# Retimed small-weight load and row broadcasts, and a reordered SiLU gate for the GLA branch

A Trainium2 kernel in Tile, reviewed for correctness before it was run.

## The reference

~~~python
import jax, jax.numpy as jnp
from jax import lax
import numpy as np
D_MODEL = 2048
BATCH = 1
SEQ = 256
DEPTH = 1
MEM_LEN = 256
EPS = 1e-6
GLA_HEADS = 4
GLA_DK = 128
GLA_DV = 256
GLA_WIDTH = GLA_HEADS * GLA_DV
GLA_KWIDTH = GLA_HEADS * GLA_DK
GLA_CHUNK = 64
GK_RANK = 16
GK_NORMALIZER = 16.0
FOX_HEADS = 8
FOX_DH = 64
FOX_WIDTH = FOX_HEADS * FOX_DH
FOX_BLOCK = 128
FORGET_BIAS_INIT = 3.0
MEM_HEADS = 4
MEM_DH = 128
MEM_WIDTH = MEM_HEADS * MEM_DH
N_BRANCH = 3
MIX_WIDTH = GLA_WIDTH + FOX_WIDTH + MEM_WIDTH
IN_SIZES = (
    GLA_KWIDTH, GLA_KWIDTH, GLA_WIDTH, GLA_WIDTH, GK_RANK,
    FOX_WIDTH, FOX_WIDTH, FOX_WIDTH, FOX_HEADS, FOX_WIDTH,
    MEM_WIDTH, MEM_WIDTH,
    N_BRANCH * D_MODEL,
)
IN_COLS = int(sum(IN_SIZES))
IN_OFFSETS = tuple(int(v) for v in np.cumsum(IN_SIZES)[:-1])
BRANCH_ROWS = (0, GLA_WIDTH, GLA_WIDTH + FOX_WIDTH, MIX_WIDTH)
kernel_name = "hybrid_gla_fox_mem_gated_merge"
def rmsnorm(x, gain):
    xf = x.astype(jnp.float32)
    out = xf * lax.rsqrt(jnp.mean(xf * xf, axis=-1, keepdims=True) + EPS)
    return (out * gain.astype(jnp.float32)).astype(x.dtype)
def gla_chunked(q, k, v, g):
    B, S, H, DK = q.shape
    DV = v.shape[-1]
    C = GLA_CHUNK
    N = S // C
    def to_chunks(t):
        return t.astype(jnp.float32).reshape(B, N, C, H, -1).transpose(1, 0, 3, 2, 4)
    qc, kc, vc, gc = to_chunks(q * (DK ** -0.5)), to_chunks(k), to_chunks(v), to_chunks(g)
    causal = jnp.tril(jnp.ones((C, C), dtype=bool))
    def step(state, inp):
        qi, ki, vi, gi = inp
        b = jnp.cumsum(gi, axis=2)
        o_inter = jnp.einsum('bhcd,bhde->bhce', qi * jnp.exp(b), state)
        diff = b[:, :, :, None, :] - b[:, :, None, :, :]
        decay = jnp.exp(jnp.where(causal[None, None, :, :, None], diff, -jnp.inf))
        scores = jnp.einsum('bhid,bhjd,bhijd->bhij', qi, ki, decay)
        o_intra = jnp.einsum('bhij,bhje->bhie', scores, vi)
        b_last = b[:, :, -1:, :]
        k_dec = ki * jnp.exp(b_last - b)
        state = state * jnp.exp(b_last[:, :, 0, :, None]) + jnp.einsum('bhcd,bhce->bhde', k_dec, vi)
        return state, o_inter + o_intra
    state0 = jnp.zeros((B, H, DK, DV), jnp.float32)
    _, outs = lax.scan(step, state0, (qc, kc, vc, gc))
    return outs.transpose(1, 0, 3, 2, 4).reshape(B, S, H, DV)
def forgetting_attention(q, k, v, log_f):
    B, S, H, Dh = q.shape
    nb = S // FOX_BLOCK
    c = jnp.cumsum(log_f, axis=1).transpose(0, 2, 1)
    kh = k.transpose(0, 2, 1, 3)
    vh = v.transpose(0, 2, 1, 3)
    q_blocks = q.transpose(0, 2, 1, 3).reshape(B, H, nb, FOX_BLOCK, Dh).transpose(2, 0, 1, 3, 4)
    cq_blocks = c.reshape(B, H, nb, FOX_BLOCK).transpose(2, 0, 1, 3)
    key_pos = jnp.arange(S)
    scale = Dh ** -0.5
    def block(args):
        qb, cqb, idx = args
        s = jnp.einsum('bhqd,bhkd->bhqk', qb, kh).astype(jnp.float32) * scale
        s = s + cqb[..., None] - c[:, :, None, :]
        q_pos = idx * FOX_BLOCK + jnp.arange(FOX_BLOCK)
        s = jnp.where(key_pos[None, :] <= q_pos[:, None], s, -jnp.inf)
        p = jax.nn.softmax(s, axis=-1)
        return jnp.einsum('bhqk,bhkd->bhqd', p.astype(vh.dtype), vh)
    out = lax.map(block, (q_blocks, cq_blocks, jnp.arange(nb)))
    return out.transpose(1, 0, 3, 2, 4).reshape(B, S, H, Dh)
def memory_attention(q, mem_k, mem_v):
    s = jnp.einsum('bqhd,bkhd->bhqk', q, mem_k).astype(jnp.float32) * (q.shape[-1] ** -0.5)
    p = jax.nn.softmax(s, axis=-1)
    return jnp.einsum('bhqk,bkhd->bqhd', p.astype(mem_v.dtype), mem_v)
def setup_inputs(seed: int = 0) -> dict:
    key = jax.random.key(seed)
    ks = jax.random.split(key, 16)
    f32 = jnp.float32
    x = jax.random.normal(ks[0], (BATCH, SEQ, D_MODEL), f32)
    mem = jax.random.normal(ks[1], (BATCH, MEM_LEN, D_MODEL), f32)
    norm_gain = 1.0 + 0.02 * jax.random.normal(ks[2], (DEPTH, D_MODEL), f32)
    w_in = jax.random.normal(ks[3], (DEPTH, D_MODEL, IN_COLS), f32) * D_MODEL ** -0.5
    w_gk_up = jax.random.normal(ks[4], (DEPTH, GK_RANK, GLA_KWIDTH), f32) * GK_RANK ** -0.5
    b_gk = 0.1 * jax.random.normal(ks[5], (DEPTH, GLA_KWIDTH), f32)
    gla_norm_gain = 1.0 + 0.02 * jax.random.normal(ks[6], (DEPTH, GLA_DV), f32)
    b_f = FORGET_BIAS_INIT + 0.1 * jax.random.normal(ks[7], (DEPTH, FOX_HEADS), f32)
    mem_norm_gain = 1.0 + 0.02 * jax.random.normal(ks[8], (DEPTH, D_MODEL), f32)
    w_mem_kv = jax.random.normal(ks[9], (DEPTH, D_MODEL, 2 * MEM_WIDTH), f32) * D_MODEL ** -0.5
    kb = jax.random.split(ks[10], 3)
    w_branch = jnp.concatenate([
        jax.random.normal(kb[0], (DEPTH, GLA_WIDTH, D_MODEL), f32) * GLA_WIDTH ** -0.5,
        jax.random.normal(kb[1], (DEPTH, FOX_WIDTH, D_MODEL), f32) * FOX_WIDTH ** -0.5,
        jax.random.normal(kb[2], (DEPTH, MEM_WIDTH, D_MODEL), f32) * MEM_WIDTH ** -0.5,
    ], axis=1)
    w_out = jax.random.normal(ks[11], (DEPTH, D_MODEL, D_MODEL), f32) * D_MODEL ** -0.5
    final_gain = 1.0 + 0.02 * jax.random.normal(ks[12], (D_MODEL,), f32)
    return {"x": x, "mem": mem, "norm_gain": norm_gain, "w_in": w_in, "w_gk_up": w_gk_up,
            "b_gk": b_gk, "gla_norm_gain": gla_norm_gain, "b_f": b_f,
            "mem_norm_gain": mem_norm_gain, "w_mem_kv": w_mem_kv, "w_branch": w_branch,
            "w_out": w_out, "final_gain": final_gain}
def reference(x, mem, norm_gain, w_in, w_gk_up, b_gk, gla_norm_gain, b_f,
              mem_norm_gain, w_mem_kv, w_branch, w_out, final_gain):
    B, S, D = x.shape
    M = mem.shape[1]
    for l in range(DEPTH):
        h = rmsnorm(x, norm_gain[l])
        z = h @ w_in[l]
        (gq, gk_, gv, ggate, gdown, fq, fk, fv, flogit, fgate,
         mq, mgate, merge) = jnp.split(z, IN_OFFSETS, axis=-1)
        gk_log = jax.nn.log_sigmoid((gdown @ w_gk_up[l] + b_gk[l]).astype(jnp.float32)) / GK_NORMALIZER
        o_a = gla_chunked(gq.reshape(B, S, GLA_HEADS, GLA_DK), gk_.reshape(B, S, GLA_HEADS, GLA_DK),
                          gv.reshape(B, S, GLA_HEADS, GLA_DV), gk_log.reshape(B, S, GLA_HEADS, GLA_DK))
        o_a = rmsnorm(o_a, gla_norm_gain[l]).reshape(B, S, GLA_WIDTH).astype(x.dtype)
        o_a = o_a * jax.nn.silu(ggate)
        log_f = jax.nn.log_sigmoid((flogit + b_f[l]).astype(jnp.float32))
        o_b = forgetting_attention(fq.reshape(B, S, FOX_HEADS, FOX_DH), fk.reshape(B, S, FOX_HEADS, FOX_DH),
                                   fv.reshape(B, S, FOX_HEADS, FOX_DH), log_f)
        o_b = o_b.reshape(B, S, FOX_WIDTH) * jax.nn.silu(fgate)
        mkv = rmsnorm(mem, mem_norm_gain[l]) @ w_mem_kv[l]
        mk, mv = jnp.split(mkv, 2, axis=-1)
        o_c = memory_attention(mq.reshape(B, S, MEM_HEADS, MEM_DH), mk.reshape(B, M, MEM_HEADS, MEM_DH),
                               mv.reshape(B, M, MEM_HEADS, MEM_DH))
        o_c = o_c.reshape(B, S, MEM_WIDTH) * jax.nn.silu(mgate)
        gates = jax.nn.sigmoid(merge.reshape(B, S, N_BRANCH, D))
        wb = w_branch[l]
        y = (gates[:, :, 0] * (o_a @ wb[BRANCH_ROWS[0]:BRANCH_ROWS[1]])
             + gates[:, :, 1] * (o_b @ wb[BRANCH_ROWS[1]:BRANCH_ROWS[2]])
             + gates[:, :, 2] * (o_c @ wb[BRANCH_ROWS[2]:BRANCH_ROWS[3]]))
        x = x + y @ w_out[l]
    return rmsnorm(x, final_gain)
_drawn_inputs = setup_inputs
def setup_inputs(seed=0):
    import zlib
    import numpy as np
    out = dict(_drawn_inputs(seed))
    spreads = {}
    factors = {'norm_gain': 4.143,
     'b_gk': 4.278,
     'gla_norm_gain': 32.192,
     'b_f': 64.0,
     'mem_norm_gain': 8.0,
     'final_gain': 8.414}
    for name, (base, spread) in spreads.items():
        noise = np.random.default_rng([zlib.crc32(name.encode()), seed]).standard_normal(out[name].shape)
        drawn = base * np.exp(spread * noise) if base else spread * noise
        out[name] = __import__('jax').numpy.asarray(drawn.astype(out[name].dtype))
    for name, factor in factors.items():
        out[name] = (out[name] * factor).astype(out[name].dtype)
    return out
~~~

## The kernel before

This version passed the check below.

Parts that the change does not touch are left out, as marked.

~~~python
import math
from contextlib import ExitStack
import numpy as np
import concourse.bass as bass
import concourse.tile as tile
from concourse import mybir
from concourse._compat import with_exitstack
F32 = mybir.dt.float32
F32R = mybir.dt.float32r
AF = mybir.ActivationFunctionType
ALU = mybir.AluOpType
AX = mybir.AxisListType
P = 128
S = 256
NT = S // P
D = 2048
KT = D // P
NB = 512
EPS = 1e-6
OFF = {}
_o = 0
for _n, _w in (
# ... lines 23 to 28 left out
IN_COLS = int(_o)
ORDER = [("in", OFF["gq"]), ("in", OFF["gk"]), ("in", OFF["gv"]), ("in", OFF["gv"] + NB),
# ... lines 31 to 37 left out
C_GAIN, C_MGAIN, C_BGK, C_GLAG, C_BF, C_N = 0, 16, 32, 36, 38, 39
QS = 128 ** -0.5
N_WARM = 7
STEPS = (32, 8, 2)
Q_OFF = (0, 96, 160)
Q_N = 192
BR_KT = (range(0, 8), range(8, 12), range(12, 16))
@with_exitstack
def body(ctx, tc, xT, memT, xn, memn, wall, wsm, wup, cst, fgain, out):
    nc = tc.nc
    MM = nc.tensor.matmul
    cpool = ctx.enter_context(tc.tile_pool(name="cpool", bufs=1))
    wpool = ctx.enter_context(tc.tile_pool(name="wpool", bufs=4))
    hpool = ctx.enter_context(tc.tile_pool(name="hpool", bufs=1))
    apool = ctx.enter_context(tc.tile_pool(name="apool", bufs=14))
    bpool = ctx.enter_context(tc.tile_pool(name="bpool", bufs=8))
    spool = ctx.enter_context(tc.tile_pool(name="spool", bufs=2))
    ps_acc = ctx.enter_context(tc.tile_pool(name="ps_acc", bufs=4, space=bass.MemoryType.PSUM))
    ps_att = ctx.enter_context(tc.tile_pool(name="ps_att", bufs=4, space=bass.MemoryType.PSUM))
# ... lines 57 to 61 left out
    def a4(shape, dt=F32):
        return apool.tile(shape, dt, tag="a4", name=nm("a"))
    def a2(shape, dt=F32):
        return bpool.tile(shape, dt, tag="a2", name=nm("b"))
    def acc():
        return ps_acc.tile([P, NB], F32, tag="acc", name=nm("acc"))
    def att():
        return ps_att.tile([P, NB], F32, tag="att", name=nm("att"))
    class Lane(list):
# ... lines 71 to 81 left out
        def drain(self):
# ... lines 83 to 86 left out
            self.skip = 0
    post, side, main = Lane(), Lane(), Lane()
    def gap(n):
        yield n
    def pull():
        post.pull()
        side.pull()
        main.pull()
    def split_w(src, hi, lo, cast=nc.scalar.copy):
        cast(hi, src)
        nc.vector.tensor_tensor(out=lo, in0=src, in1=hi.bitcast(F32), op=ALU.subtract)
    N_STREAM = len(ORDER) - 1
    raws, parts, last_w = {}, {}, {}
    done = [0, 0, 0]
    def whole(q):
        if q not in last_w:
            last_w[q] = tuple(hpool.tile([P, 4, NB], F32R, tag=f"{t}12_{q}", name=nm("last")) for t in "xm")
        return last_w[q]
    def w_load(upto):
        while done[0] <= min(upto, 4 * N_STREAM + 1):
            i, q = divmod(done[0], 4)
            raws[done[0]] = wpool.tile([P, 4, NB], F32, tag="raw", name=nm("raw"), bufs=3)
# ... lines 109 to 113 left out
    def w_cast(upto):
        while done[1] <= min(upto, 8 * N_STREAM + 3):
# ... lines 116 to 121 left out
            else:
                hi = wpool.tile([P, 2, NB], F32R, tag="hi", name=nm("hi"))
            if q < 4:
                lo = wpool.tile([P, 2, NB], F32R, tag="lo", name=nm("lo"))
# ... lines 126 to 133 left out
    def w_sub(upto):
        while done[2] <= min(upto, 8 * N_STREAM + 3):
# ... lines 136 to 140 left out
            else:
                lo = wpool.tile([P, 2, NB], F32R, tag="lo", name=nm("lo"))
# ... lines 143 to 184 left out
        for kt, hi, lo in w_kts(i, group // 2 or 1):
            held.append((kt, hi, lo))
            if len(held) < group:
                continue
            for c in range(4):
                if ps[c] is None:
                    ps[c] = bank()
                cs_ = slice(c * P, (c + 1) * P)
                for kt, hi, lo in held:
                    hk = h_of(h, kt)
                    MM(ps[c], lhsT=hi[:, cs_], rhs=hk.rearrange("p a s -> p (a s)"),
                       start=(kt == 0), stop=False, skip_group_check=True)
                    MM(ps[c][:, :S], lhsT=lo[:, cs_], rhs=hk[:, 0, :], start=False,
                       stop=(kt == KT - 1), skip_group_check=True)
                if group == 4:
                    pull()
                    if c % 2 == 0:
                        w_sub(8 * i + kt // 2 + 1 + c // 2)
                    if kt == KT - 1:
                        if c > 1:
                            add(c - 2)
                        if c:
                            copy(c - 1)
            if group < 4:
                pull()
            held = []
        rest = range(2, 4) if group == 4 else range(4)
        if group < 4:
            copy(0)
        def last():
            yield 1
            for c in rest:
                if c + 1 < 4:
                    copy(c + 1)
                add(c)
                yield 1
        post.append(last())
    def rsqrt(r, m4, n):
        p = spool.tile([P, n], F32, tag="nw_p", name=nm("nwp"))
        u = spool.tile([P, n], F32, tag="nw_u", name=nm("nwu"))
        nc.scalar.activation(p, m4, AF.Ln)
        nc.scalar.activation(p, p, AF.Exp, scale=-0.5)
        yield 3
        nc.vector.tensor_tensor(out=u, in0=p, in1=p, op=ALU.mult)
        nc.vector.scalar_tensor_tensor(out=u, in0=u, scalar=-1.0, in1=m4, op0=ALU.mult, op1=ALU.mult)
        nc.vector.scalar_tensor_tensor(out=r, in0=u, scalar=3.0, in1=p, op0=ALU.add, op1=ALU.mult)
    def rms_of(src, col, stage):
        ssq = spool.tile([P, NT, 2], F32, tag="ssq", name=nm("ssq"))
        for t in range(NT):
            held = []
            for c in range(2):
                raw = stage()
                nc.sync.dma_start(raw, src[:, t, c * 1024:(c + 1) * 1024])
                held.append(raw)
            yield 5
            for c in range(2):
                nc.scalar.activation(held[c], held[c], AF.Square, accum_out=ssq[:, t, c:c + 1])
                yield 1
        ms = spool.tile([P, NT], F32, tag="ms", name=nm("ms"))
        nc.vector.tensor_tensor(out=ms, in0=ssq[:, :, 0], in1=ssq[:, :, 1], op=ALU.add)
        nc.vector.tensor_scalar(ms, ms, 4.0 / D, 4 * EPS, ALU.mult, ALU.add)
        yield from rsqrt(col, ms, NT)
    def row_of(col, row):
        dg = a2([P, NT, P])
        for t in range(NT):
            nc.vector.tensor_scalar(dg[:, t, :], ident, col[:, t:t + 1], None, ALU.mult)
        yield 2
        ps = att()
        MM(ps[:, :S], lhsT=ones, rhs=dg.rearrange("p t s -> p (t s)"), start=True, stop=True)
        yield 1
        nc.scalar.copy(row, ps[:, :S])
        yield 1
    cs = cpool.tile([P, C_N], F32, name="cs")
    nc.scalar.dma_start(cs, cst)
    warm = cpool.tile([P, 1], F32, name="warm")
    nc.gpsimd.memset(warm, 1.0)
    nc.scalar.activation(warm, warm, AF.Ln)
    ident = cpool.tile([P, P], F32, name="ident")
    ones = cpool.tile([P, P], F32, name="ones")
    nc.vector.memset(ones, 1.0)
    nc.gpsimd.affine_select(out=ident, in_=ones, pattern=[[-1, P]],
                            compare_op=ALU.is_equal, fill=0.0, base=0,
                            channel_multiplier=1)
    warm_ps = att()
    for _ in range(N_WARM):
        MM(warm_ps[:, :P], lhsT=ones, rhs=ones, start=True, stop=True)
    x12, xraws = [], []
    def high_x(h, raw, k, gc):
        nc.scalar.activation(h[:, k, 0, :], raw, AF.Copy, scale=gc)
    def low_x(h, raw, k, gc):
        nc.vector.scalar_tensor_tensor(out=h[:, k, 1, :], in0=raw, scalar=gc,
                                       in1=h[:, k, 0, :].bitcast(F32), op0=ALU.mult, op1=ALU.subtract)
    def new_h(tag, g):
        return hpool.tile([P, 4, 2, S], F32R, tag=f"{tag}{g}", name=nm(tag))
    m12 = []
    def split_mem(g, raw):
        for k in range(5):
            if k < 4:
                high_x(m12[g], raw[:, k, :], k, cs[:, C_MGAIN + 4 * g + k:C_MGAIN + 4 * g + k + 1])
            if k:
                low_x(m12[g], raw[:, k - 1, :], k - 1, cs[:, C_MGAIN + 4 * g + k - 1:C_MGAIN + 4 * g + k])
            yield 2
    def load_mem():
        for g in range(4):
            m12.append(new_h("m12_", g))
            raw = a4([P, 4, S])
            nc.sync.dma_start(raw, memT[:, 4 * g:4 * g + 4, :])
            yield 3
            if g:
                yield from split_mem(g - 1, old)
            old = raw
        yield 1
        yield from split_mem(3, old)
    def first_piece(g, s, raw, hi, lo):
        if s == 0:
            xraws.append(a4([P, 4, S]))
            x12.append(new_h("x12_", g))
        step = 1 if g < 2 else 2
        for k in range(0, 2, step):
            ks = slice(2 * s + k, 2 * s + k + step)
            kts = slice(4 * g + ks.start, 4 * g + ks.stop)
            nc.sync.dma_start(xraws[g][:, ks, :], xT[:, kts, :])
            cut = (0, 256, NB) if kts.start == 0 else (0, NB)
            for a, b in zip(cut, cut[1:]):
                nc.sync.dma_start(raw[:, ks, a:b], wall[0, :, kts, a:b])
            for j in range(ks.start, ks.stop):
                kt = 4 * g + j
                high_x(x12[g], xraws[g][:, j, :], j, cs[:, C_GAIN + kt:C_GAIN + kt + 1])
                low_x(x12[g], xraws[g][:, j, :], j, cs[:, C_GAIN + kt:C_GAIN + kt + 1])
                for a, b in zip(cut, cut[1:]):
                    split_w(raw[:, j, a:b], hi[:, j - 2 * s, a:b], lo[:, j - 2 * s, a:b])
        if (g, s) == (1, 1):
            nc.sync.dma_start(wsr, wsm)
            nc.sync.dma_start(w3r, wup)
    zs = []
    wsr = cpool.tile([P, KT, 24], F32, name="wsr")
    w3r = a2([96, 512])
    w3 = cpool.tile([96, 512], F32R, name="w3")
    sm = cpool.tile([64, S], F32, name="sm")
    def small():
        for g in range(2):
            z0 = a4([P, 8, P], F32)
            nc.gpsimd.memset(z0, 0.0)
            ws = a4([P, 8, P], F32R)
            nc.gpsimd.tensor_copy(ws, z0)
            zs.append(ws)
        yield 3
        for g in range(2):
            ws, wr = zs[g], wsr[:, 8 * g:8 * g + 8, :]
            for (a, b, wdt) in ((0, 0, 16), (32, 16, 8)):
                nc.vector.tensor_copy(ws[:, :, a:a + wdt], wr[:, :, b:b + wdt])
                nc.vector.tensor_tensor(out=ws[:, :, 64 + a:64 + a + wdt], in0=wr[:, :, b:b + wdt],
                                        in1=ws[:, :, a:a + wdt].bitcast(F32), op=ALU.subtract)
            yield 3
        nc.scalar.copy(w3, w3r)
        nc.vector.tensor_tensor(out=w3[32:64], in0=w3r[32:64], in1=w3[32:64].bitcast(F32), op=ALU.subtract)
        sp = acc()
        for kts, n in ((range(0, 8), 3), (range(8, 12), 4), (range(12, 16), 1)):
            for kt in kts:
                MM(sp, lhsT=zs[kt // 8][:, kt % 8, :], rhs=h_of(x12, kt).rearrange("p a s -> p (a s)"),
                   start=(kt == 0), stop=(kt == KT - 1))
            yield n
        nc.scalar.copy(sm, sp[0:64, S:])
        nc.vector.tensor_tensor(out=sm, in0=sp[0:64, :S], in1=sm, op=ALU.add)
        nc.vector.tensor_tensor(out=sm, in0=sp[64:128, :S], in1=sm, op=ALU.add)
        yield 1
    xcol = cpool.tile([P, NT], F32, name="xcol")
    xrow = cpool.tile([P, S], F32, name="xrow")
    mcol = cpool.tile([P, NT], F32, name="mcol")
    mrow = cpool.tile([P, S], F32, name="mrow")
    G = {}
    def scale_T(r, row, by=1.0):
        nc.vector.scalar_tensor_tensor(out=r, in0=r, scalar=by, in1=row.unsqueeze(1).to_broadcast([P, 4, S]),
                                       op0=ALU.mult, op1=ALU.mult)
    def proj_T(h, *then):
        r = a4([P, 4, S])
        transposed(h, w_block(), r)
        for t in then:
            post.append(t(r))
        return r
    def scaled(row, by=1.0):
        def then(r):
            yield 1
            scale_T(r, row(), by)
        return then
    def proj_N(h, col):
        ps = natural(h, range(KT), w_kts(w_block()))
        r = a4([P, NT, NB])
        def evac():
            for t in range(NT):
                yield 1
                nc.scalar.activation(r[:, t, :], ps[t], AF.Copy, scale=col[:, t:t + 1])
        post.append(evac())
        return r
    gmask = cpool.tile([P, len(STEPS), Q_N], F32, name="gmask")
    gpair = cpool.tile([P, 64], F32, name="gpair")
    fmask = cpool.tile([P, 3 * P], F32, name="fmask")
    def make_masks():
        nc.gpsimd.memset(gmask, 1.0)
        for li, s in enumerate(STEPS):
            for b in range(3):
                w, nb = (3 - b) * s, 32 // s
                mk_ = gmask[:, li, Q_OFF[b]:Q_OFF[b] + nb * w].rearrange("p (b s) -> p b s", s=w)
                nc.gpsimd.affine_select(out=mk_, in_=mk_, pattern=[[-4 * s, nb], [0, w]],
                                        compare_op=ALU.is_ge, fill=0.0, base=-b * s, channel_multiplier=1)
                nc.gpsimd.affine_select(out=mk_, in_=mk_, pattern=[[4 * s, nb], [0, w]],
                                        compare_op=ALU.is_ge, fill=0.0, base=(b + 1) * s - 1, channel_multiplier=-1)
        nc.gpsimd.affine_select(out=gpair, in_=ones[:, :64], pattern=[[-2, 64]], compare_op=ALU.is_equal,
                                fill=0.0, base=0, channel_multiplier=1)
        nc.gpsimd.memset(fmask, 0.0)
        for c in (0, 2):
            nc.gpsimd.affine_select(out=fmask[:, c * P:(c + 1) * P], in_=fmask[:, c * P:(c + 1) * P],
                                    pattern=[[-1, P]], compare_op=ALU.is_ge, fill=-1e30,
                                    base=0, channel_multiplier=1)
    def scale_first():
        yield from rms_of(xn, xcol, lambda: a4([P, 1024]))
        yield from row_of(xcol, xrow)
        nc.vector.tensor_tensor(out=sm, in0=sm, in1=xrow[0:64], op=ALU.mult)
        scale_T(G["q"], xrow, QS)
        yield 1
        G["row"] = xrow
    def log_sigmoid(*args):
        for dst, u, tmp in args:
            nc.scalar.activation(tmp, u, AF.Abs)
        for dst, u, tmp in args:
            nc.scalar.activation(tmp, tmp, AF.Exp, scale=-1.0)
        yield 3
        for dst, u, tmp in args:
            nc.scalar.activation(tmp, tmp, AF.Ln, bias=1.0)
        yield 3
        for dst, u, tmp in args:
            nc.vector.scalar_tensor_tensor(out=dst, in0=u, scalar=0.0, in1=tmp,
                                           op0=ALU.min, op1=ALU.subtract)
        yield 1
    def gla_decay():
        gu = a4([P, 4, S])
        gt = a4([P, 4, S])
        fl = sm[32:40, :]
        fc = cpool.tile([64, 2, S], F32, name="fc")
        z3 = a2([96, S], F32R)
        nc.scalar.copy(z3[0:32], sm[0:32])
        nc.scalar.copy(z3[32:64], sm[0:32])
        nc.vector.tensor_tensor(out=z3[64:96], in0=sm[0:32], in1=z3[0:32].bitcast(F32), op=ALU.subtract)
        yield 1
        for c in range(2):
            ps = att()
            for j in range(2):
                h = 2 * c + j
                MM(ps[:, j * S:(j + 1) * S], lhsT=w3[:, h * P:(h + 1) * P], rhs=z3,
                   start=True, stop=True)
            yield 1
            for j in range(2):
                h = 2 * c + j
                nc.vector.tensor_scalar(gu[:, h, :], ps[:, j * S:(j + 1) * S],
                                        cs[:, C_BGK + h:C_BGK + h + 1], None, ALU.add)
        nc.vector.tensor_scalar(fl, fl, cs[32:40, C_BF:C_BF + 1], None, ALU.add)
        yield 1
        one = a4([P, 4, S])
        nc.gpsimd.memset(one, 1.0)
        nc.gpsimd.memset(one.rearrange("p h (t i) -> p h t i", t=2)[:, :, :, 0:1], 0.0)
        yield from log_sigmoid((gu, gu, gt), (fc[32:40, 1, :], fl, fc[32:40, 0, :]))
        gB = a4([P, 1024])
        for c in range(2):
            nc.vector.tensor_tensor_scan(out=gB[:, c * 512:(c + 1) * 512],
                                         data0=one[:, 2 * c:2 * c + 2].rearrange("p h s -> p (h s)"),
                                         data1=gu[:, 2 * c:2 * c + 2].rearrange("p h s -> p (h s)"),
                                         initial=0.0, op0=ALU.mult, op1=ALU.add)
            yield 1
        G["B"] = gB
        nc.vector.tensor_tensor_scan(out=fc[32:40, 0, :], data0=ones[32:40, 0:1].to_broadcast([8, S]),
                                     data1=fc[32:40, 1, :], initial=0.0, op0=ALU.mult, op1=ALU.add)
        nc.vector.tensor_scalar(fc[32:40, 1, :], fc[32:40, 0, :], -1.0, None, ALU.mult)
        G["fc"] = (fc[32:40, 0, :], fc[32:40, 1, :])
        yield 1
    def gla_scores():
        gB, gq, gk = G["B"], G["q"], G["k"]
        gqf, gkf = gq.rearrange("p h s -> p (h s)"), gk.rearrange("p h s -> p (h s)")
        B4 = gB.rearrange("p (h t i) -> p h t i", h=4, t=2)
        def blocks(x, half, s):
            return x[:, 512 * half:512 * half + 512].rearrange("p (b s) -> p b s", s=s)
        def of_q(Q, b, s):
            w = (3 - b) * s
            return Q[:, :, Q_OFF[b]:Q_OFF[b] + 32 * (3 - b)].rearrange("p e (b s) -> p e b s", s=w)
        def later(x, half, b, s):
            v = blocks(x, half, 4 * s)[:, :, (b + 1) * s:]
            return v.rearrange("p (e b) s -> p e b s", e=4)
        def prep_keys(s):
            E = a4([P, 1024])
            Bv = gB.rearrange("p (b s) -> p b s", s=s)
            nc.vector.tensor_tensor(out=E.rearrange("p (b s) -> p b s", s=s),
                                    in0=Bv[:, :, s - 1:s].to_broadcast([P, 1024 // s, s]), in1=Bv,
                                    op=ALU.subtract)
            return E
        def prep_queries(s, half):
            Q = a4([P, 4, Q_N])
            for b in range(3):
                w, nb = (3 - b) * s, 32 // s
                end = blocks(gB, half, 4 * s)[:, :, (b + 1) * s - 1:(b + 1) * s]
                nc.vector.tensor_tensor(
                    out=of_q(Q, b, s), in0=later(gB, half, b, s),
                    in1=end.rearrange("p (e b) s -> p e b s", e=4).to_broadcast([P, 4, nb, w]),
                    op=ALU.subtract)
            return Q
        def times_q(Q, s, half):
            for b in range(3):
                nc.vector.tensor_tensor(out=of_q(Q, b, s), in0=of_q(Q, b, s),
# ... lines 491 to 493 left out
        def prep_pairs(half):
            Q = a4([P, 4, Q_N])
# ... lines 496 to 509 left out
        yield 2
        nc.scalar.activation(cd[:, :, 0, :], cd[:, :, 0, :], AF.Exp, scale=1.0 / 16)
        nc.scalar.activation(cd[:, :, 1, :], B4[:, :, 1, :], AF.Exp, scale=1.0 / 16)
        yield 3
        nc.vector.tensor_tensor(out=cd[:, :, 0, :], in0=cd[:, :, 0, :], in1=gk[:, :, :P], op=ALU.mult)
# ... lines 515 to 519 left out
        yield 1
        gX = G["X"] = a2([P, 4, P])
        nc.scalar.copy(gX, ps.rearrange("p (a b) -> p a b", a=4))
        for li in range(len(STEPS) + 1):
            s = STEPS[li] if li < len(STEPS) else None
            Qs = []
            if s:
                E = prep_keys(s)
                yield 2
                nc.scalar.activation(E, E, AF.Exp, scale=1.0 / 16)
                Qs.append(prep_queries(s, 0))
                yield 2
                nc.vector.tensor_tensor(out=E, in0=E, in1=gkf, op=ALU.mult)
                nc.scalar.activation(Qs[0], Qs[0], AF.Exp, scale=1.0 / 16)
                yield 2
                Qs.append(prep_queries(s, 1))
                yield 2
                nc.scalar.activation(Qs[1], Qs[1], AF.Exp, scale=1.0 / 16)
                times_q(Qs[0], s, 0)
                yield 2
                times_q(Qs[1], s, 1)
                yield 2
            else:
                E = gkf
# ... lines 544 to 546 left out
                for half in range(2):
                    odd = Qs[half][:, :, :64]
                    nc.scalar.activation(odd, odd, AF.Exp, scale=1.0 / 16)
                yield 2
                for half in range(2):
                    times_odd(Qs[half], half)
                yield 2
            for c in range(4):
# ... lines 555 to 569 left out
                yield 1
                for dst, mask, src in places:
                    nc.vector.copy_predicated(
                        dst, mask.bitcast(U32).unsqueeze(1).to_broadcast(list(src.shape)), src)
            yield 1
    def gla_out():
        oa = G["o"] = [a4([P, 1024]) for _ in range(NT)]
        gss = cpool.tile([P, NT, 4], F32, name="gss")
        for t in range(NT):
            for c in range(2):
# ... lines 580 to 589 left out
                for j in range(2):
                    h = 2 * c + j
                    junk = a2([P, 256])
                    nc.scalar.activation(junk, ps[:, j * 256:(j + 1) * 256], AF.Square,
                                         accum_out=gss[:, t, h:h + 1])
# ... lines 595 to 597 left out
        grs = cpool.tile([P, NT, 4], F32, name="grs")
        yield from rsqrt(grs.rearrange("p t h -> p (t h)"), gss.rearrange("p t h -> p (t h)"), 8)
        G["rstd"] = grs
        yield 1
    def aug(tiles, scale, c_row, cval):
        def then(r):
            for g in range(2):
# ... lines 605 to 608 left out
                for j in range(2):
                    yield 1
                    hs = slice(64 * j, 64 * j + 64)
                    nc.vector.scalar_tensor_tensor(
                        out=a[0:64, j::2, :], in0=r[hs, 2 * g:2 * g + 2, :], scalar=scale,
                        in1=xrow[hs].unsqueeze(1).to_broadcast([64, 2, S]),
                        op0=ALU.mult, op1=ALU.mult)
        return then
    def fox():
        ob = G["ob"] = a4([P, 4, S])
        sums = cpool.tile([P, 8, NT], F32, name="fsum")
        mx = cpool.tile([P, 8, NT], F32, name="fmx")
# ... lines 621 to 628 left out
        def masked(h):
            sb = sbs[h] = a2([P, 3 * P])
            for t, sl in tiles:
                nc.vector.tensor_tensor_reduce(
                    out=sb[:, sl], in0=pss[h][:, sl], in1=fmask[:, sl], scale=1.0, scalar=-3e38,
                    op0=ALU.add, op1=ALU.max, accum_out=mx[:, h, t:t + 1])
            nc.vector.tensor_scalar(mx[:, h, :], mx[:, h, :], -1.0, None, ALU.mult)
# ... lines 636 to 647 left out
        def moved(h):
            pts[h] = a2([P, 3 * P])
            nc.vector.tensor_copy(pts[h], tps[h][:, :3 * P])
        def values(p):
# ... lines 652 to 682 left out
                    normed(h)
                yield 2
    def memory():
        om = G["om"] = a4([P, 4, S])
        mx = cpool.tile([P, 4, NT], F32, name="mmx")
        sums = cpool.tile([P, 4, NT], F32, name="msum")
        prs, pts = {}, {}
        yield 5
        for h in range(6):
            if h >= 2:
                if h % 2 == 0:
                    po = att().rearrange("p (h s) -> p h s", h=2)
                for m in range(2):
                    MM(po[:, h % 2, :], lhsT=mv[:, m, (h - 2) * P:(h - 1) * P], rhs=pts[h - 2][:, m, :],
                       start=(m == 0), stop=(m == 1))
                yield 1
                if h % 2 == 1:
                    nc.scalar.copy(om[:, h - 3:h - 1, :], po)
            if 1 <= h < 5:
                pt_ps = att().rearrange("p (m s) -> p m s", m=2)
                for m in range(2):
                    for t in range(NT):
                        nc.tensor.transpose(pt_ps[:, m, t * P:(t + 1) * P],
                                            prs[h - 1][:, t, m * P:(m + 1) * P], ident)
                yield 1
                pt = pts[h - 1] = a2([P, 2, S])
                nc.vector.tensor_copy(pt, pt_ps)
            if h < 4:
                ps = att().rearrange("p (t s) -> p t s", t=NT)
                pr = prs[h] = a2([P, NT, S])
                for t in range(NT):
                    MM(ps[:, t, :], lhsT=mqT[:, h, t * P:(t + 1) * P], rhs=mkT[:, h, :], start=True, stop=True)
                yield 1
                nc.vector.tensor_reduce(mx[:, h, :], ps, AX.X, ALU.max)
                nc.vector.tensor_scalar(mx[:, h, :], mx[:, h, :], -QS, None, ALU.mult)
                yield 1
                for t in range(NT):
                    nc.scalar.activation(pr[:, t, :], ps[:, t, :], AF.Exp, bias=mx[:, h, t:t + 1], scale=QS,
                                         accum_out=sums[:, h, t:t + 1])
                yield 2
                nc.vector.reciprocal(sums[:, h, :], sums[:, h, :])
                for t in range(NT):
                    nc.vector.tensor_scalar(pr[:, t, :], pr[:, t, :], sums[:, h, t:t + 1], None, ALU.mult)
                yield 2
    oT = [None] * 4
    def to_T(first, src, gain):
        for c in range(4):
            ct = first + c
            g, k = ct // 4, ct % 4
            if oT[g] is None:
                oT[g] = hpool.tile([P, 4, 2, S], F32R, tag=f"m12_{g}", name=nm("oT"))
            ps = att()
            for t in range(NT):
                nc.tensor.transpose(ps[:, t * P:(t + 1) * P], src(c, t), ident)
            yield 1
            sc = gain(c)
            nc.scalar.activation(oT[g][:, k, 0, :], ps[:, :S], AF.Copy, scale=sc)
            nc.vector.scalar_tensor_tensor(out=oT[g][:, k, 1, :], in0=ps[:, :S], scalar=sc,
                                           in1=oT[g][:, k, 0, :].bitcast(F32), op0=ALU.mult, op1=ALU.subtract)
    def silu_gate(dst, rstd):
        ps = natural(x12, range(KT), w_kts(w_block()))
        def evac():
            sgs = [a2([P, NB]) for _ in range(NT)]
            for t in range(NT):
                nc.scalar.activation(sgs[t], ps[t], AF.Sigmoid, scale=xcol[:, t:t + 1])
            for t in range(NT):
                nc.vector.scalar_tensor_tensor(out=sgs[t], in0=ps[t], scalar=xcol[:, t:t + 1], in1=sgs[t],
                                               op0=ALU.mult, op1=ALU.mult)
                yield 1
            for t in range(NT):
                for j in range(2):
                    sl = slice(j * 256, (j + 1) * 256)
                    nc.vector.scalar_tensor_tensor(out=dst(t)[:, sl], in0=dst(t)[:, sl],
                                                   scalar=rstd()[:, t, j:j + 1], in1=sgs[t][:, sl],
                                                   op0=ALU.mult, op1=ALU.mult)
                yield 1
            yield 1
        return evac()
    def silu_gate_T(key, g):
        def then(z):
            yield 1
            scale_T(z, xrow)
            yield 1
            sg = a4([P, 4, S])
            nc.scalar.activation(sg, z, AF.Sigmoid)
            nc.vector.tensor_tensor(out=z, in0=z, in1=G[key], op=ALU.mult)
            yield 2
            nc.vector.tensor_tensor(out=z, in0=z, in1=sg, op=ALU.mult)
            yield 1
            oT[g] = hpool.tile([P, 4, 2, S], F32R, tag=f"m12_{g}", name=nm("oT"))
            nc.scalar.copy(oT[g][:, :, 0, :], z)
            yield 1
            nc.vector.tensor_tensor(out=oT[g][:, :, 1, :], in0=z, in1=oT[g][:, :, 0, :].bitcast(F32),
                                    op=ALU.subtract)
        proj_T(x12, then)
    side.append(small())
    gq = G["q"] = a4([P, 4, S])
    main.append(gap(11))
    main.append(scale_first())
    transposed(x12, w_block(), gq, att, 1)
    make_masks()
    side.append(load_mem())
    side.append(gap(10))
    side.append(rms_of(memn, mcol, lambda: a4([P, 1024])))
    side.append(row_of(mcol, mrow))
    G["k"] = proj_T(x12, scaled(lambda: G["row"]))
    main.append(gla_decay())
    main.append(gla_scores())
    gv = [proj_N(x12, xcol)]
    gv.append(proj_N(x12, xcol))
    main.append(gla_out())
    qa, ka = [], []
    proj_T(x12, aug(qa, 0.125, 64, lambda: G["fc"][0]))
    proj_T(x12, aug(ka, 1.0, 65, lambda: G["fc"][1]))
    fv = proj_N(x12, xcol)
    main.append(fox())
    side.drain()
    mkT = proj_T(m12, scaled(lambda: mrow))
    mv = proj_N(m12, mcol)
    mqT = proj_T(x12, scaled(lambda: xrow))
    main.append(memory())
    for cc in range(2):
        gate = silu_gate(lambda t, cc=cc: G["o"][t][:, cc * NB:(cc + 1) * NB],
                         lambda cc=cc: G["rstd"][:, :, 2 * cc:2 * cc + 2])
        post.append(gate)
        post.append(to_T(4 * cc, lambda c, t, cc=cc: G["o"][t][:, cc * NB + c * P:cc * NB + (c + 1) * P],
                         gain=lambda c: cs[:, C_GLAG + c % 2:C_GLAG + c % 2 + 1]))
    silu_gate_T("ob", 2)
    silu_gate_T("om", 3)
    main.drain()
    yT = []
    def y_to_T(n, y):
        yield 2
        for c2 in range(2):
            yt = a4([P, 2, 2, S], F32R)
            yT[n].append(yt)
            ps = att().rearrange("p (c s) -> p c s", c=2)
            for c in range(2):
                for t in range(NT):
                    cc = 2 * c2 + c
                    nc.tensor.transpose(ps[:, c, t * P:(t + 1) * P], y[:, t, cc * P:(cc + 1) * P], ident)
            yield 1
            nc.scalar.copy(yt[:, :, 0, :], ps)
            nc.vector.tensor_tensor(out=yt[:, :, 1, :], in0=ps, in1=yt[:, :, 0, :].bitcast(F32),
                                    op=ALU.subtract)
    def open_gate(ps, gt_):
        for t in range(NT):
            yield 1
            nc.scalar.activation(gt_[:, t, :], ps[t], AF.Sigmoid, scale=xcol[:, t:t + 1])
    def gated(br, ps, gt_, y):
        for t in range(NT):
            yield 1
            nc.vector.tensor_tensor(out=gt_[:, t, :], in0=ps[t], in1=gt_[:, t, :], op=ALU.mult)
        if br:
            for t in range(NT):
                yield 1
                nc.vector.tensor_tensor(out=y[:, t, :], in0=y[:, t, :], in1=gt_[:, t, :], op=ALU.add)
    for n in range(4):
        gates = []
        for br in range(3):
            ps = natural(x12, range(KT), w_kts(w_block()))
            gates.append(a4([P, NT, NB]))
            post.append(open_gate(ps, gates[br]))
        src = w_kts(w_block())
        for br in range(3):
            kts = BR_KT[br]
            ps = natural(oT, kts, (next(src) for _ in kts))
# ... lines 850 to 853 left out
    fs = [cpool.tile([P, 6], F32, name=f"fs{t}") for t in range(NT)]
    def residual(n, t, ps, sl, i):
        xt = xr[n][:, t, sl]
        nc.vector.tensor_tensor(out=xt, in0=ps, in1=xt, op=ALU.add)
        sq = a2([P, NB])
        nc.scalar.activation(sq[:, sl], xt, AF.Square, accum_out=fs[t][:, i:i + 1])
        g = fg[n // 2][:, (n % 2) * NB + sl.start:(n % 2) * NB + sl.stop]
        nc.vector.tensor_tensor(out=xt, in0=xt, in1=g, op=ALU.mult)
    def residual_in_psum(n, t, ps, sl, i):
        sq = a2([P, NB])
        nc.scalar.activation(sq[:, sl], ps, AF.Square, accum_out=fs[t][:, i:i + 1])
    def finish(t, n_sums, last=None):
        f = spool.tile([P, 6], F32, tag="fin", name=nm("fin"))
# ... lines 867 to 875 left out
        for n in (0, 2, 1, 3):
            x_, o_ = xr[n][:, t, :], out[t * P:(t + 1) * P, n * NB:(n + 1) * NB]
            if n == 3 and last is not None:
                ps, sl = last
                nc.vector.scalar_tensor_tensor(out=x_[:, sl], in0=ps, scalar=rr,
                                               in1=fg[1][:, NB + sl.start:NB + sl.stop],
                                               op0=ALU.mult, op1=ALU.mult)
                nc.scalar.activation(x_[:, :sl.start], x_[:, :sl.start], AF.Copy, scale=rr)
            elif n == 2:
                nc.scalar.activation(x_, x_, AF.Copy, scale=rr)
            else:
                nc.vector.tensor_scalar(x_, x_, rr, None, ALU.mult)
# ... lines 888 to 898 left out
    def late_loads():
        held = []
        def last_quarter(q):
            held.append(hpool.tile([P, 4, NB], F32, tag="mx"[q] + "12_3", name=nm("lraw")))
# ... lines 903 to 995 left out
def kernel(**inputs):
# ... lines 997 to 1000 left out
    args = [nc.dram_tensor(k, v.shape, mybir.dt.from_np(v.dtype), kind="ExternalInput").ap()
            for k, v in arrays.items()]
    args.append(nc.dram_tensor("out", (S, D), F32, kind="ExternalOutput").ap())
# ... lines 1004 to 1008 left out
~~~

## The change

The change moves the small-projection weight loads later in the opening stream, so that the main weight pieces reach the DMA queue first. Some waits between producer and consumer steps in the side and main lanes are lengthened so that engines do not stall on fresh results. The GLA output gate now copies the scaled projection out of PSUM at once, which frees the banks sooner. It then multiplies the normalised output by z, and afterwards by sigmoid(z), which is still SiLU.

~~~diff
--- before.py
+++ after.py
@@ -243,13 +243,13 @@
         ms = spool.tile([P, NT], F32, tag="ms", name=nm("ms"))
         nc.vector.tensor_tensor(out=ms, in0=ssq[:, :, 0], in1=ssq[:, :, 1], op=ALU.add)
         nc.vector.tensor_scalar(ms, ms, 4.0 / D, 4 * EPS, ALU.mult, ALU.add)
         yield from rsqrt(col, ms, NT)
-    def row_of(col, row):
+    def row_of(col, row, wait=2):
         dg = a2([P, NT, P])
         for t in range(NT):
             nc.vector.tensor_scalar(dg[:, t, :], ident, col[:, t:t + 1], None, ALU.mult)
-        yield 2
+        yield wait
         ps = att()
         MM(ps[:, :S], lhsT=ones, rhs=dg.rearrange("p t s -> p (t s)"), start=True, stop=True)
         yield 1
         nc.scalar.copy(row, ps[:, :S])
@@ -312,9 +312,9 @@
                 high_x(x12[g], xraws[g][:, j, :], j, cs[:, C_GAIN + kt:C_GAIN + kt + 1])
                 low_x(x12[g], xraws[g][:, j, :], j, cs[:, C_GAIN + kt:C_GAIN + kt + 1])
                 for a, b in zip(cut, cut[1:]):
                     split_w(raw[:, j, a:b], hi[:, j - 2 * s, a:b], lo[:, j - 2 * s, a:b])
-        if (g, s) == (1, 1):
+        if (g, s) == (2, 1):
             nc.sync.dma_start(wsr, wsm)
             nc.sync.dma_start(w3r, wup)
     zs = []
     wsr = cpool.tile([P, KT, 24], F32, name="wsr")
@@ -327,9 +327,9 @@
             nc.gpsimd.memset(z0, 0.0)
             ws = a4([P, 8, P], F32R)
             nc.gpsimd.tensor_copy(ws, z0)
             zs.append(ws)
-        yield 3
+        yield 6
         for g in range(2):
             ws, wr = zs[g], wsr[:, 8 * g:8 * g + 8, :]
             for (a, b, wdt) in ((0, 0, 16), (32, 16, 8)):
                 nc.vector.tensor_copy(ws[:, :, a:a + wdt], wr[:, :, b:b + wdt])
@@ -424,9 +424,9 @@
         z3 = a2([96, S], F32R)
         nc.scalar.copy(z3[0:32], sm[0:32])
         nc.scalar.copy(z3[32:64], sm[0:32])
         nc.vector.tensor_tensor(out=z3[64:96], in0=sm[0:32], in1=z3[0:32].bitcast(F32), op=ALU.subtract)
-        yield 1
+        yield 2
         for c in range(2):
             ps = att()
             for j in range(2):
                 h = 2 * c + j
@@ -741,23 +741,25 @@
                                            in1=oT[g][:, k, 0, :].bitcast(F32), op0=ALU.mult, op1=ALU.subtract)
     def silu_gate(dst, rstd):
         ps = natural(x12, range(KT), w_kts(w_block()))
         def evac():
-            sgs = [a2([P, NB]) for _ in range(NT)]
+            zs = [a2([P, NB]) for _ in range(NT)]
             for t in range(NT):
-                nc.scalar.activation(sgs[t], ps[t], AF.Sigmoid, scale=xcol[:, t:t + 1])
-            for t in range(NT):
-                nc.vector.scalar_tensor_tensor(out=sgs[t], in0=ps[t], scalar=xcol[:, t:t + 1], in1=sgs[t],
-                                               op0=ALU.mult, op1=ALU.mult)
-                yield 1
+                nc.scalar.activation(zs[t], ps[t], AF.Copy, scale=xcol[:, t:t + 1])
+            yield 2
             for t in range(NT):
                 for j in range(2):
                     sl = slice(j * 256, (j + 1) * 256)
                     nc.vector.scalar_tensor_tensor(out=dst(t)[:, sl], in0=dst(t)[:, sl],
-                                                   scalar=rstd()[:, t, j:j + 1], in1=sgs[t][:, sl],
+                                                   scalar=rstd()[:, t, j:j + 1], in1=zs[t][:, sl],
                                                    op0=ALU.mult, op1=ALU.mult)
                 yield 1
-            yield 1
+            for t in range(NT):
+                nc.scalar.activation(zs[t], zs[t], AF.Sigmoid)
+            yield 2
+            for t in range(NT):
+                nc.vector.tensor_tensor(out=dst(t), in0=dst(t), in1=zs[t], op=ALU.mult)
+                yield 1
         return evac()
     def silu_gate_T(key, g):
         def then(z):
             yield 1
@@ -783,9 +785,9 @@
     make_masks()
     side.append(load_mem())
     side.append(gap(10))
     side.append(rms_of(memn, mcol, lambda: a4([P, 1024])))
-    side.append(row_of(mcol, mrow))
+    side.append(row_of(mcol, mrow, 6))
     G["k"] = proj_T(x12, scaled(lambda: G["row"]))
     main.append(gla_decay())
     main.append(gla_scores())
     gv = [proj_N(x12, xcol)]
~~~

## The check

The check is the build for the chip, then a run in the instruction-level simulator with its race detector on. The run must end, and the outputs must be finite and agree with the reference within bounds. The ways it can end:

A. it passes
B. a data race: two accesses to the same memory (SBUF, PSUM or DRAM) that nothing orders, a PSUM bank conflict among them
C. a semaphore race: a wait that different increments can meet, or an increment or clear that is not ordered with a wait and can change what the wait sees
D. deadlock or hang: instructions wait on each other for ever, whether the build finds the cycle, the simulator stops, or the run times out
E. NaN or inf turns up in an output or on the way
F. wrong values: finite, but they differ from the reference by more than the check allows
G. a read of memory that was never written or still holds another tile's data, or an access out of bounds
H. the build refuses the kernel: no space, an operand or instruction that the hardware rules do not allow, or a check of the builder such as low-precision accumulation
I. the chip stops the program with an error

## The review, before the run

The emission order is counted in pulls, reading `yield n` as "resume n pulls later". The first projection has group 1 and pulls once per kt, giving pulls 0 to 15. The k projection pulls once per `c`, giving pulls 16 to 31.

**`wsr` written before read.** Its DMA moves from piece 3, `(1, 1)`, to piece 5, `(2, 1)`. The reader in `small()` moves from pull 3 to pull 6.
- Before: after kt 3 (eighth 1), piece 3 had to be emitted, a lookahead of two eighths.
- After: at kt 6 (eighth 3), piece 5 must be emitted, again a lookahead of two.
- The DMA moves by four kts and the reader by only three pulls, so slack shrinks, but the requirement per eighth is the same.
- It holds if `w_kts` casts at the start of each eighth. That code is not shown, and casting between the two kts of an eighth could break it.
- `w3r` is first read at pull 12, which is safe.

**PSUM `acc` slots.** `sp` now takes its matmuls at pulls 12, 15 and 19 and is read at pull 20. Formerly these were 9, 12 and 16, with the read at 17.
- The k projection first writes its four banks before pulls 16, 17, 18 and 19.
- The fourth is therefore the fifth live `acc` tile while `sp` is still open; the pool has four.
- It must wait for `sp`. The remaining `sp` matmuls need only `zs[1]` and `x12[3]`, both produced in the first block. The readers need only `sp` and `sm`.
- Nothing on that path needs the waiting bank or a later `acc` tile, so the scheduler can run it first. The result is a stall, not a cycle.

**`sm` before its consumers.** `small()` finishes `sm` at pull 20. `scale_first` multiplies `sm` at about pull 32 (11 + 14 + 3 + 4), then `gla_decay` reads it. Safe.

**Side lane.** It grows by seven pulls, to roughly 108. `side.drain()` still precedes `mkT`, so `m12`, `mcol` and `mrow` are all emitted before use. `dg` holds one of eight `a2` slots for four more pulls. Its matmul needs no later `a2` tile.

**Main lane.** `gla_decay` adds one pull.
- `G["row"]` is set before this delay. `G["fc"]` is ready near 48 and used after 80.
- `G["o"]` and `G["rstd"]` are still read two pulls after the gate starts, as before.
- `G["ob"]` is read near pull 213. `fox` should end well earlier, though its yields are partly hidden.

**`silu_gate` data flow.** `zs` is local to `evac` and does not disturb the outer `zs`.
- Both PSUM reads are the `AF.Copy` activations with `scale=xcol[:, t:t + 1]`, the form `proj_N` already uses.
- Each half of `dst(t)` is scaled by its own `rstd()[:, t, j:j + 1]` and by z. Sigmoid then overwrites z in place, and a full-width multiply finishes.
- z is consumed by the first multiply before it is overwritten. Tile tracks that WAR dependency.
- The product is o·rstd·z·sigmoid(z) as before, with only rounding order changed and no overflow risk at these magnitudes.

**Post lane length.** A gate takes 8 pulls instead of 5, and `to_T` about 4 more. That is 12 against 16 pulls per projection, if `natural` pulls per kt. `to_T` is appended after the gate, so it transposes finished data. Three merge-gate projections follow before `natural(oT, ...)`, so `oT` is filled.

**`a2` pressure.** The two `zs` tiles live longer beside about four tiles of `memory()`. Their release depends on `G["o"]`, not on later `a2` tiles.

**Hardware rules.** Operands share start partitions, and dtypes and shapes are unchanged. All synchronisation comes from Tile.

Least trusted: the pair formed by the `(2, 1)` DMA and `yield 6`, followed by the five-into-four `acc` overlap.

A 82%, B 1%, C 1%, D 6%, E 1%, F 2%, G 4%, H 3%, I 0%.

Forecast: A

## The result

The version deadlocked.

~~~text
DeadlockException: Deadlock detected!
Tile acc63_491 (needed by I-492, InstMatmult from kernel.py::195) is waiting for a slot of tag 'acc' of pool 'ps_acc' (bufs=4); all of that tag's slots are held by acc49_374, acc55_448, acc57_460, acc58_472.
Tile hi64_506 (needed by I-507, InstTensorCopy from kernel.py::132) is waiting for a slot of tag 'hi' of pool 'wpool' (bufs=4); all of that tag's slots are held by hi43_337, hi47_360, hi50_391, hi54_446.
Tile raw70_545 (needed by I-546, InstDMACopy from kernel.py::112) is waiting for a slot of tag 'raw' of pool 'wpool' (bufs=3); all of that tag's slots are held by raw42_315, raw52_395, raw62_489.
If the tiles on a line above must be live at the same time, raise bufs= for their tag or give some of them another tag.
  line 1006, in kernel: with tile.TileContext(nc) as tc:
~~~

## The repair

A later version passed the same check. Against the failing version:

~~~diff
--- before.py
+++ after.py
@@ -329,19 +329,19 @@
             nc.gpsimd.tensor_copy(ws, z0)
             zs.append(ws)
         yield 6
         for g in range(2):
             ws, wr = zs[g], wsr[:, 8 * g:8 * g + 8, :]
             for (a, b, wdt) in ((0, 0, 16), (32, 16, 8)):
                 nc.vector.tensor_copy(ws[:, :, a:a + wdt], wr[:, :, b:b + wdt])
                 nc.vector.tensor_tensor(out=ws[:, :, 64 + a:64 + a + wdt], in0=wr[:, :, b:b + wdt],
                                         in1=ws[:, :, a:a + wdt].bitcast(F32), op=ALU.subtract)
-            yield 3
+            yield 1
         nc.scalar.copy(w3, w3r)
         nc.vector.tensor_tensor(out=w3[32:64], in0=w3r[32:64], in1=w3[32:64].bitcast(F32), op=ALU.subtract)
         sp = acc()
         for kts, n in ((range(0, 8), 3), (range(8, 12), 4), (range(12, 16), 1)):
             for kt in kts:
                 MM(sp, lhsT=zs[kt // 8][:, kt % 8, :], rhs=h_of(x12, kt).rearrange("p a s -> p (a s)"),
                    start=(kt == 0), stop=(kt == KT - 1))
             yield n
         nc.scalar.copy(sm, sp[0:64, S:])
~~~

## Why

**Placing the tiles.** I-492 at `kernel.py::195` is the first `MM(ps[c], ...)` in `transposed`. The first projection takes its banks from `att`, so the `acc` tiles of that moment belong to the k projection and to `sp = acc()` in `small()`. The message shows `acc49_374` as the oldest holder, then `acc55_448`, `acc57_460` and `acc58_472`, with `acc63_491` waiting.

Counting gives the roles. One pass of `for c in range(4)` emits eight matmuls, four kts times two. `acc55`, `acc57` and `acc58` are therefore c = 0, 1 and 2 of the first group, `acc63` is c = 3, and `acc49` is `sp`.

The numbers agree. After `acc63_491` come eight matmuls, I-492 to I-499. Pull 19 then emits one `copy` and one `add` of the earlier projection and the four `sp` matmuls for kts 12 to 15. That fills 500 to 505, and the next tile is `hi64_506`. So the last `sp` matmuls are I-502 to I-505 by this count.

**Code order.** Counting pulls from 0, 16 in the first projection and then one per c:
- Before the change, `sp` is opened at pull 9, its last matmuls come at 16, and `sm` reads it at 17.
- After `yield 3` became `yield 6`, those are 12, 19 and 20.
- The c = 3 bank is first written between pulls 18 and 19.

Before the change, all uses of `sp` precede the fourth k bank. After it, the waiter I-492 stands earlier in the code than the holder's last matmuls and readers. Five `acc` tiles are then live with `bufs=4`. I-492 needs the slot of `sp`, and `sp` is freed only by work that stands behind I-492.

**The other lines.** The four `hi` slots are full when `hi64` is wanted. The c = 3 matmuls still need the weights of kts 0 to 3, so the tiles carrying them cannot be released. Casts and raw loads stop behind that. I-507, the cast into `hi64`, also precedes the readers of `sp`, which come one pull later.

**What is not settled.** I-502 to I-505 need no waiting tile themselves, yet the build did not get past I-492. One possible reason is that they share TensorE with it. Another is that the `sm` operations sit behind I-507 on one engine. The message does not say which, and the body of `w_cast` is not shown in full.

**The repair.** It turns `yield 3` inside `for g in range(2):` into `yield 1`, which moves everything after that loop four pulls earlier. `sp` is opened at 8, its last matmuls come at 15, and it is read at 16. All of that precedes c = 3's first write, so the fifth `acc` tile again waits only on earlier code. This cures the fault. `yield 6` stays, so the weight copies still start at pull 6.

**Not involved.** The repaired version passed with `row_of(mcol, mrow, 6)`, the `yield 2` in `gla_decay`, the `(2, 1)` load point and the rewritten `silu_gate` all unchanged. The moved load is at most the occasion for the longer wait.

## On a chip

No program came out of the build, so nothing would reach a chip from this version. If the same order were emitted by hand with semaphores, TensorE would hang: the Trainium skill, page "TensorE: Matmul & The Clock Gate", says that matmuls start and finish in program order, so the last `sp` matmuls could not pass the one that waits for the bank of `sp`. The hang itself was not run.

## The review in hindsight

The review found the exact place. It gave 12, 15, 19 and 20 for `sp`, named the fourth k bank as the fifth live `acc` tile, and listed the overlap second among its least trusted points.

The step that went wrong is: "Nothing on that path needs the waiting bank or a later `acc` tile, so the scheduler can run it first. The result is a stall, not a cycle." It checked data needs and `acc` slots, and took for granted that later matmuls would overtake a blocked earlier one on the same engine. It also did not ask what else stands between the blocked matmul and the readers at pull 20. The weights cast next, for a later group, need `hi` tiles, and `wpool` has `bufs=4`, with some slots held by the very group that was stuck.

The review's own figures held the warning. The read of `sp` moved from pull 17 to pull 20, across the fourth bank's first write between 18 and 19. In the passing version the fourth bank's slot depended only on earlier code, and in the new one it depended on later code. That change of order deserved far more than 6% for D.

## What to carry to other kernels

When a change delays one of several interleaved instruction streams, list for each tag of each pool the first write of every tile and the last use of the tile whose slot it will take. In a `tc.manual_schedule` region, as here, if that last use now stands later in the code than the new tile's first write, treat it as a deadlock. The possibility that the scheduler might reorder is no proof of safety, as this run shows. Adding to a `yield` in such a lane can change how many tiles are live at once, so recount the slots as if a tile had been added.
